# A change to a kernel

A Trainium2 kernel in raw Bass. Each change is traced through the code before it is run; then its result is given, and at the end why.

## The inputs

From the reference program:

~~~python
D_MODEL = 1024
BATCH = 1
SEQ = 256
DEPTH = 1
LRU_WIDTH = 1024
LRU_BLOCKS = 16
LRU_BLOCK_W = LRU_WIDTH // LRU_BLOCKS
CONV_WIDTH = 4
LRU_C = 8.0
HEAD_DIM = 64
N_Q_HEADS = 16
N_KV_HEADS = 4
Q_PER_KV = N_Q_HEADS // N_KV_HEADS
ATTN_WIDTH = N_Q_HEADS * HEAD_DIM
KV_WIDTH = N_KV_HEADS * HEAD_DIM
WINDOW = 128
BLOCK = 128
ROPE_THETA = 10000.0
D_FF = 2816
MACARON_SCALE = 0.5
NORM_EPS = 1e-6
MASK_VALUE = -1e30
IN_WIDTH = 2 * LRU_WIDTH + ATTN_WIDTH + 2 * KV_WIDTH + 2 * D_MODEL
IN_SPLITS = (
    LRU_WIDTH,
    2 * LRU_WIDTH,
    2 * LRU_WIDTH + ATTN_WIDTH,
    2 * LRU_WIDTH + ATTN_WIDTH + KV_WIDTH,
    2 * LRU_WIDTH + ATTN_WIDTH + 2 * KV_WIDTH,
    2 * LRU_WIDTH + ATTN_WIDTH + 2 * KV_WIDTH + D_MODEL,
)
DEPTH_2 = 2
CONV_WIDTH_2 = 512
CONV_GROUPS = 8
CONV_K = 3
MLA_HEADS = 8
MLA_Q_LORA = 256
MLA_KV_LORA = 128
MLA_NOPE = 64
MLA_ROPE = 32
MLA_V = 64
MLA_QK = MLA_NOPE + MLA_ROPE
DIL_PATTERNS = ((128, 1), (512, 4), (2048, 16))
DIL_HEADS = 8
def setup_inputs(seed=0):
    out = dict(first_inputs(seed))
    for name, value in second_inputs(seed + 1).items():
        if name != "x":
            out[name + "_2"] = value
    return out
def setup_inputs(seed=0):
    import zlib
    import numpy as np
    out = dict(_drawn_inputs(seed))
    spreads = {}
    factors = {'lru_b_a': 8.0,
     'lru_b_x': 8.0,
     'attn_sinks': 2.697,
     'ffn2_post_g': 3.133,
     'norm_g_2': 4.304,
     'b_gate_2': 4.319,
     'conv_b_2': 25.754,
     'q_a_norm_g_2': 8.0,
     'kv_a_norm_g_2': 8.0,
     'mla_q_norm_g_2': 8.0,
     'mla_k_norm_g_2': 8.0,
     'dil_q_norm_g_2': 30.447,
     'dil_k_norm_g_2': 30.14}
    for name, (base, spread) in spreads.items():
        noise = np.random.default_rng([zlib.crc32(name.encode()), seed]).standard_normal(out[name].shape)
        drawn = base * np.exp(spread * noise) if base else spread * noise
        out[name] = jnp.asarray(drawn.astype(out[name].dtype))
    for name, factor in factors.items():
        out[name] = (out[name] * factor).astype(out[name].dtype)
    return out
~~~

## The kernel

This version passes the check below. Parts that the changes do not touch are left out, as marked.

~~~python
import math
from contextlib import ExitStack
import concourse.bass as bass
import numpy as np
from concourse import mybir
F32 = mybir.dt.float32
F32R = mybir.dt.float32r
ALU = mybir.AluOpType
ACT = mybir.ActivationFunctionType
AX = mybir.AxisListType
P = 128
SEQ = 256
TOK = SEQ // P
D = 1024
KD = D // P
D_FF = 2816
FF_STEP = 256
FF_STEPS = D_FF // FF_STEP
# ... lines 19 to 24 stand in the diff
FFN_TAIL = 12864
BIG = 1e33
NEG = -1e30
HEAD = 64
HALF = HEAD // 2
Q_HEADS = 16
# ... lines 31 to 33 left out
MLA_HEADS = 8
NOPE = 64
# ... lines 36 to 54 left out
LAYER_CHUNKS = 22
# ... lines 56 to 68 left out
        at, after = layer_at(layer), layer_at(layer + 1)
# ... lines 70 to 78 left out
        at, s = min(free)
# ... lines 80 to 94 left out
B_CONVB, B_BA, B_BX, B_LAM, B_SINK = 56, 64, 72, 80, 88
N_B1 = B_SINK + Q_HEADS
L_NORM, L_CONVW, L_CONVB, L_QA, L_KVA, L_DQ, L_DK, L_GQ = 0, 8, 20, 24, 26, 27, 30, 33
L_GK = L_GQ + ROPE2
# ... lines 99 to 104 stand in the diff
    def __init__(self, eng, sem):
        self.eng, self.sem, self.n = eng, sem, 0
    def mark(self, ins):
        ins.then_inc(self.sem, 1)
# ... lines 109 to 131 left out
UNITS1 = [(qt, even_odd(heads)) for qt, heads in units_two_tiles(Q_HEADS)]
UNITS1_BY_DVE = 3
UNITS_MLA = units_two_tiles(MLA_HEADS)
UNITS_LAYER = len(UNITS_MLA) + len(DIL_UNITS)
def block_program(nc, x, x_feat, weights, consts, params1, gains, lru_w, layer_params, gate_bias, out):
    ctx = ExitStack()
    with ctx:
        def sb(name, shape, dt=F32, align=32):
            return ctx.enter_context(nc.sbuf_tensor(name, shape, dt, align_bytes=align))
        def sem(name):
            return ctx.enter_context(nc.semaphore(name))
        raw = sb("raw", [P, RAW, TILE])
        w_hi = sb("w_hi", [P, BASE_SLOTS, TILE], F32R, ROW)
        w_lo = sb("w_lo", [P, BASE_SLOTS, TILE], F32R, ROW)
        x_hi = sb("x_hi", [P, KD, SEQ], F32R, ROW)
        x_lo = sb("x_lo", [P, KD, SEQ], F32R, ROW)
# ... lines 148 to 151 left out
        res = sb("res", [P, TOK, D])
# ... lines 153 to 228 left out
        def slot(t):
            s = SLOT_OF[t]
            if s < BASE_SLOTS:
                return w_hi[:, s, :], w_lo[:, s, :]
            if s >= BASE_SLOTS + 4:
                return tail_hi[:, s - BASE_SLOTS - 4, :], tail_lo[:, s - BASE_SLOTS - 4, :]
            hi, lo, f = ((y2_hi, y2_lo, 4), (y2_hi, y2_lo, 0), (y1_hi, y1_lo, 4), (y1_hi, y1_lo, 0))[s - BASE_SLOTS]
            return [v[:, f:f + 4, :].rearrange("p f s -> p (f s)") for v in (hi, lo)]
        psum = ctx.enter_context(nc.psum_tensor("psum", [P, 8, 512], F32))
        def gate_bank(i, tok):
            return (0, 1, 3)[(2 * i + tok) % 3]
# ... lines 240 to 247 left out
        def sums_of(u):
            qt, heads = UNITS1[u]
            lo = qt * Q_HEADS + min(heads)
            return lo, lo + len(heads)
        def norm_count(n, tok, b):
            return 4 * n + 2 * tok + b + 1 if n else b + 1
        def hidden_count(f, i, toks):
            return (FF_STEPS + 1) * f + i + 1 + (toks[0] if len(toks) == 1 else 0)
        def pair(fill):
            return psum[:, 2 * (fill % 2):2 * (fill % 2) + 2, :]
# ... lines 258 to 263 left out
        def wide(b, n):
            return psum[:, b:8, :].rearrange("p b n -> p (b n)")[:, 0:n]
        HEAD_BANKS = [(6, 0, 0), (7, 4, 0), (6, 0, 1), (7, 4, 1)]
        def head_bank(e):
            bank, f0, tok = HEAD_BANKS[e]
            return (psum[:, bank, :].rearrange("p (f q) -> p f q", q=P),
                    (slice(None), slice(f0, f0 + 4), slice(tok * P, (tok + 1) * P)))
        raw_loaded = [sem(f"raw_loaded{i}") for i in range(RAW)]
# ... lines 272 to 274 left out
        hi_ready = sem("hi_ready")
        lo_ready = sem("lo_ready")
        weights_used = sem("weights_used")
# ... lines 278 to 283 stand in the diff
        gain_loaded = sem("gain_loaded")
        layer_loaded = sem("layer_loaded")
        bias_loaded = sem("bias_loaded")
        x_ready = sem("x_ready")
        x_stored = sem("x_stored")
# ... lines 289 to 298 left out
        norm_lo = sem("norm_lo")
# ... lines 300 to 328 left out
        conv_done = sem("conv_done")
        lru_loaded = sem("lru_loaded")
        gate_squashed = sem("gate_squashed")
# ... lines 332 to 337 stand in the diff
        decay_squared = sem("decay_squared")
        gelu_squared = sem("gelu_squared")
        gelu_arg = sem("gelu_arg")
# ... lines 341 to 392 left out
        def _(sp):
            for t in range(ALL_TILES):
                if t < KD // 2:
# ... lines 396 to 413 stand in the diff
            pool.wait_ge(power_set, 1)
            jobs = 0
            def inverse_root(at, n, width, done, factor=1.0):
                nonlocal jobs
                jobs = jobs + 1
                pool.tensor_scalar(mean[:, 0:n], squares[:, at:at + n],
                                   1.0 / (width * factor ** 2), EPS / factor ** 2,
                                   ALU.mult, ALU.add).then_inc(mean_ready, 1)
                pool.wait_ge(mean_ready, jobs)
                pool.tensor_tensor(rstd[:, at:at + n], mean[:, 0:n], power[:, 0:n], ALU.pow).then_inc(done, 1)
            def pre_root(n, tok):
                pool.wait_ge(squares_ready, TOK * n + tok + 1)
                inverse_root(tok, 1, D, rstd_ready)
                pool.wait_ge(rstd_ready, TOK * n + tok + 1)
            def post_root(n, tok):
                pool.wait_ge(post_squares, TOK * n + tok + 1)
                inverse_root(2 + tok, 1, D, post_rstd, (0.5, 1.0, 0.5)[n])
# ... lines 431 to 457 left out
        def _(act):
            step = Steps(act, act_step)
            next_tile = 0
# ... lines 461 to 466 stand in the diff
                nonlocal next_tile
                for _ in range(most):
                    if next_tile < ALL_TILES and FREE_AT[next_tile] <= done:
                        split_hi(next_tile)
                        next_tile += 1
            def pre_square(n, tok):
                if n == 0:
                    act.wait_ge(x_loaded[tok], 16)
                else:
                    act.wait_ge(x_ready, TOK * (n - 1) + tok + 1)
                junk = (probs, probs_t)[tok if n == 0 else 0][:, :] if n in (0, 2) else norm[:, tok, :]
                act.activation(junk, res[:, tok, :], ACT.Square,
                               accum_out=squares[:, tok:tok + 1]).then_inc(squares_ready, 1)
            def post_square(n, tok, last):
                if tok == 0:
                    act.wait_ge(first_rows_done, n + 1)
                else:
                    act.wait_ge(weights_used, last)
                act.activation(norm[:, tok, :], wide(4 + 2 * tok, D), ACT.Square,
                               accum_out=squares[:, 2 + tok:3 + tok]).then_inc(post_squares, 1)
            def x_copy(n, tok):
                for b in range(2):
                    act.wait_ge(norm_turned, 4 * (n - 1) + 2 * tok + b + 1)
                    act.activation(x_hi[:, 4 * b:4 * b + 4, tok * P:(tok + 1) * P],
                                   psum[:, 4 + 2 * tok + b, :].rearrange("p (k s) -> p k s", s=P), ACT.Copy
                                   ).then_inc(norm_hi, 1)
            def first_copy(q):
                act.wait_ge(feat_loaded[q], 16)
                for k in (2 * q, 2 * q + 1):
                    ins = act.activation(x_hi[:, k, :], first_feat(k), ACT.Copy, scale=first_gain[:, k:k + 1])
# ... lines 497 to 499 left out
            def bank_copies(dst, f0, src, scale, done):
                for b in range(2):
                    act.activation(dst[:, f0 + 2 * b:f0 + 2 * b + 2, :].rearrange("p f s -> p (f s)"),
                                   src[:, 512 * b:512 * (b + 1)], ACT.Copy, scale=scale).then_inc(done, 1)
# ... lines 504 to 507 left out
            def swish(f, i, tok, base):
                if tok == 0:
                    act.wait_ge(gate_done, FF_STEPS * f + i + 1)
                else:
                    act.wait_ge(weights_used, gate_tile(base, i) + 4)
                n = 2 * (FF_STEPS * f + i) + tok
                if i:
                    act.wait_ge(half_swish, n - 1)
                else:
                    act.wait_ge(scale_ready, 2 * (TOK * f + tok) + 1)
                act.activation(ff_t[:, tok, :], psum[:, gate_bank(i, tok), 0:FF_STEP], ACT.Tanh,
                               scale=ff_scale[:, tok:tok + 1]).then_inc(swish_tanh, 1)
            def hidden_copy(f, i, toks):
                act.wait_ge(hidden_turned, hidden_count(f, i, toks))
                cols = slice(toks[0] * P, (toks[-1] + 1) * P)
                h = 2 * (i % 2)
                act.activation(y1_hi[:, h:h + 2, cols], psum[:, 2, :].rearrange("p (a s) -> p a s", s=SEQ)[:, :, cols],
                               ACT.Copy).then_inc(hidden_hi, 1)
# ... lines 526 to 530 left out
            def ffn(f, base):
                if f == 1:
                    swish(1, 0, 0, base)
                    refill(base, 2)
                    x_copy(2, 1)
# ... lines 536 to 544 stand in the diff
                swish_first = f == 1
                if swish_first:
                    swish(f, 1, 0, base)
                if f == 0:
# ... lines 549 to 553 left out
                if not swish_first:
                    swish(f, 1, 0, base)
                    swish(f, 1, 1, base)
                refill(base + 7)
                if swish_first:
                    swish(f, 1, 1, base)
                refill(base + 8)
                hidden_copy(f, 1, (0, 1))
                refill(base + 9)
# ... lines 563 to 574 stand in the diff
                        refill(g + 5)
                    if f == 0 and i == 2:
                        act.dma_start(par, params1).then_inc(params_loaded, 16)
                    if f == 0 and i == 3:
# ... lines 579 to 587 left out
                swish(f, i, 0, base)
# ... lines 589 to 597 left out
                swish(f, i, 1, base)
# ... lines 599 to 614 left out
            def probs_copy(u):
                if u == 4:
                    return
                act.wait_ge(probs_turned, u)
                act.activation(probs_t[:, 0:512], psum[:, 4, :], ACT.Copy).then_inc(probs_act, 1)
            def chunk_done(at):
                act.wait_ge(weights_used, at)
# ... lines 622 to 637 left out
            act.activation(kv_tok, pair(F_KV), ACT.Copy).then_inc(act_freed, 1)
# ... lines 639 to 642 left out
            def scale_probs(u):
                act.wait_ge(sums_inverted, u - UNITS1_BY_DVE + 1)
                for lo, hi, col in rows1[u]:
                    ins = act.activation(probs[:, lo:hi], probs[:, lo:hi], ACT.Copy, scale=sum_recip[:, col:col + 1])
                ins.then_inc(probs_scaled, 1)
            def heads_copy(e):
                v, part = head_bank(e)
                act.wait_ge(values_ready, (1, 2, 4, 6)[e])
                act.activation(y2_hi[part], v, ACT.Copy).then_inc(heads_hi, 1)
# ... lines 652 to 676 left out
            for c in range(2, MIX_CHUNKS - 2):
# ... lines 678 to 693 left out
                if c in (2, 3):
                    h = c - 2
                    act.activation(q_tok[:, :, h * 512:(h + 1) * 512], pair(F_Q0 + h), ACT.Copy).then_inc(act_freed, 1)
# ... lines 697 to 708 left out
                if c == 6:
                    act.activation(gelu[:, 0:4, :], pair(F_GATE0).rearrange("p b (f s) -> p (b f) s", s=SEQ), ACT.Copy
# ... lines 711 to 720 left out
                if c == 5:
                    act.wait_ge(qk_turned, 2)
                    act.activation(k_t.rearrange("p a s -> p (a s)"), psum[:, 4, :], ACT.Copy).then_inc(k_copied, 1)
# ... lines 724 to 738 left out
                if c == 14:
                    act.wait_ge(merged_turned, 1)
                    bank_copies(x_hi, 0, wide(4, 1024), 0.5, merged_hi)
# ... lines 742 to 751 stand in the diff
                    act.wait_ge(conv_done, 2)
                    decay_tanh(c - 7)
                    decay(c - 7)
# ... lines 755 to 765 left out
            bank_copies(x_hi, 4, second_half(F_PA0), 0.5, merged_hi)
# ... lines 767 to 783 left out
            for l in range(LAYERS):
# ... lines 785 to 797 left out
                def dil_evict(j):
# ... lines 799 to 803 left out
                    act.activation(z, pair(fill_of(1 + j)), ACT.Copy).then_inc(act_freed, 1)
# ... lines 805 to 811 left out
                def dil_copy(j):
# ... lines 813 to 823 left out
                    act.activation(dst, turned, ACT.Copy, scale=gain).then_inc(dil_copied, 1)
                for c in range(1, LAYER_CHUNKS + 2):
# ... lines 826 to 833 left out
                    if c == 3:
# ... lines 835 to 839 left out
                        act.activation(mla_v.rearrange("p t (h n) -> p (t h) n", n=HEAD), up[:, :, NOPE:P],
                                       ACT.Copy).then_inc(up_copied, 1)
                    if c != 3 and c < LAYER_CHUNKS + 1:
                        chunk_done(t)
                    if c == 1:
# ... lines 845 to 851 left out
                        act.activation(z[:, :, 0:416], pair(0)[:, :, 0:416], ACT.Copy).then_inc(act_freed, 1)
# ... lines 853 to 860 left out
                    if c == 8:
                        act.activation(dil_v[:, 0, :, :], pair(fill_of(c - 1)), ACT.Copy).then_inc(act_freed, 1)
# ... lines 863 to 918 left out
                    if c == 2:
# ... lines 920 to 926 left out
                        for tok in range(TOK):
                            act.activation(qk[:, tok, 0:MLA_HEADS, :].rearrange("p h n -> p (h n)"),
                                           wide(2 * ((3 + tok) % 2), MLA_HEADS * QK), ACT.Copy).then_inc(act_freed, 1)
# ... lines 930 to 933 left out
                    if c == 17:
                        act.wait_ge(ya_ready, At(1, l, 1))
                        act.activation(y1_hi[:, 0:4, :], a_z, ACT.Copy, scale=0.5).then_inc(ya_hi, 1)
# ... lines 937 to 962 left out
        def _(dve):
            step = Steps(dve, dve_step)
            next_tile = 0
            def split_lo(t):
                hi, lo = slot(t)
                dve.wait_ge(hi_ready, t + 1)
                dve.tensor_tensor(lo, raw[:, t % RAW, :], hi.bitcast(F32), ALU.subtract).then_inc(lo_ready, 1)
            def refill(done, most=2):
                nonlocal next_tile
                for _ in range(most):
                    if next_tile < ALL_TILES and FREE_AT[next_tile] <= done:
                        split_lo(next_tile)
                        next_tile += 1
            def rest(out_, in_, scale, hi):
                return dve.scalar_tensor_tensor(out_, in_, scale, hi.bitcast(F32), ALU.mult, ALU.subtract)
            def bank_rests(lo, hi, f0, src, scale, copied, n, done):
                for b in range(2):
                    fs = slice(f0 + 2 * b, f0 + 2 * b + 2)
                    dve.wait_ge(copied, (n + (b + 1)))
                    rest(lo[:, fs, :].rearrange("p f s -> p (f s)"), src[:, 512 * b:512 * (b + 1)], scale,
                         hi[:, fs, :].rearrange("p f s -> p (f s)")).then_inc(done, 1)
# ... lines 984 to 987 left out
            def post_add(n, tok):
                dve.wait_ge(post_rstd, TOK * n + tok + 1)
                dve.scalar_tensor_tensor(res[:, tok, :], norm[:, tok, :], rstd[:, 2 + tok:3 + tok],
                                         res[:, tok, :], ALU.mult, ALU.add).then_inc(x_ready, 1)
            def pre_scale(n, tok):
                dve.wait_ge(pre_loaded[n], 16)
                if n == 2:
                    dve.wait_ge(x_ready, TOK * (n - 1) + tok + 1)
                    dve.tensor_tensor(norm[:, tok, :], res[:, tok, :], pre_rows[n], ALU.mult).then_inc(pre_scaled, 1)
# ... lines 997 to 1000 left out
            def x_rest(n, tok):
                for b in range(2):
                    part = (slice(None), slice(4 * b, 4 * b + 4), slice(tok * P, (tok + 1) * P))
                    dve.wait_ge(norm_hi, norm_count(n, tok, b))
                    dve.tensor_tensor(x_lo[part], psum[:, 4 + 2 * tok + b, :].rearrange("p (k s) -> p k s", s=P),
                                      x_hi[part].bitcast(F32), ALU.subtract).then_inc(norm_lo, 1)
            def first_rest(q):
                dve.wait_ge(norm_hi, norm_count(0, 0, q))
                for k in (2 * q, 2 * q + 1):
                    ins = rest(x_lo[:, k, :], first_feat(k), first_gain[:, k:k + 1], x_hi[:, k, :])
                ins.then_inc(norm_lo, 1)
# ... lines 1012 to 1017 left out
            def swiglu(f, i, toks):
                ff = (ff_a, ff_b)[i % 2]
                n = TOK * (FF_STEPS * f + i)
                for tok in toks:
                    dve.wait_ge(swish_tanh, n + tok + 1)
                    dve.scalar_tensor_tensor(ff[:, tok, :], ff_t[:, tok, :], 1.0, psum[:, gate_bank(i, tok), 0:FF_STEP],
                                             ALU.add, ALU.mult).then_inc(half_swish, 1)
                for tok in toks:
                    dve.wait_ge(half_swish, n + tok + 1)
                    if i == 0:
                        dve.wait_ge(scale_ready, 2 * (TOK * f + tok) + 2)
                    dve.scalar_tensor_tensor(ff[:, tok, :], ff[:, tok, :], ff_scale[:, TOK + tok:TOK + tok + 1],
                                             psum[:, gate_bank(i, tok), FF_STEP:2 * FF_STEP], ALU.mult, ALU.mult
                                             ).then_inc(hidden_ready, 1)
            def hidden_rest(f, i, toks):
                dve.wait_ge(hidden_hi, hidden_count(f, i, toks))
                cols = slice(toks[0] * P, (toks[-1] + 1) * P)
                h = 2 * (i % 2)
                dve.tensor_tensor(y1_lo[:, h:h + 2, cols],
                                  psum[:, 2, :].rearrange("p (a s) -> p a s", s=SEQ)[:, :, cols],
                                  y1_hi[:, h:h + 2, cols].bitcast(F32), ALU.subtract).then_inc(hidden_lo, 1)
            def ffn(f, base):
                if f == 1:
                    swiglu(1, 0, (0,))
                    x_rest(2, 1)
# ... lines 1043 to 1051 stand in the diff
                if f == 1:
                    swiglu(1, 1, (0,))
                if f == 0:
                    hidden_rest(0, 0, (0, 1))
# ... lines 1056 to 1059 left out
                if f == 0:
                    swiglu(0, 1, (0, 1))
                refill(base + 7)
                if f == 1:
                    swiglu(1, 1, (1,))
                refill(base + 8)
                hidden_rest(f, 1, (0, 1))
                refill(base + 9)
# ... lines 1068 to 1078 stand in the diff
                        refill(g + 5)
                    if f == 0 and i in (5, 6):
                        block1_constants(i - 5)
# ... lines 1082 to 1084 left out
                swiglu(f, i, (0,))
# ... lines 1086 to 1094 left out
                swiglu(f, i, (1,))
# ... lines 1096 to 1116 left out
            def probs_copy(u, blocks):
                dve.wait_ge(probs_turned, u)
                if u == 4:
                    dve.tensor_copy(probs_t[:, 0:512], psum[:, 4, :]).then_inc(probs_act, 1)
                n = (blocks - 4) * P
                dve.tensor_copy(probs_t[:, 512:512 + n], psum[:, 5, 0:n]).then_inc(probs_dve, 1)
# ... lines 1123 to 1187 left out
            def add_sinks(u):
                part = slice(*sums_of(u))
# ... lines 1190 to 1199 left out
            def heads_rest(e):
                v, part = head_bank(e)
# ... lines 1202 to 1213 left out
            def invert_sums(u):
                part = slice(*sums_of(u))
                add_sinks(u)
                dve.reciprocal(sum_recip[:, part], scores_sum[:, part]).then_inc(sums_inverted, 1)
# ... lines 1218 to 1228 left out
            def gelu_input(half):
                fs = slice(4 * half, 4 * half + 4)
                dve.wait_ge(gelu_squared, 1)
                dve.scalar_tensor_tensor(flat(lru_e[:, fs, :]), flat(lru_e[:, fs, :]), 1.0 / GELU_A,
                                         flat(gelu[:, fs, :]), ALU.add, ALU.mult).then_inc(gelu_arg, 1)
            def gelu_output(half):
                fs = slice(4 * half, 4 * half + 4)
                dve.wait_ge(gelu_tanh, 1)
                dve.scalar_tensor_tensor(flat(gelu[:, fs, :]), flat(lru_e[:, fs, :]), 1.0, flat(gelu[:, fs, :]),
                                         ALU.add, ALU.mult).then_inc(gelu_ready, 1)
            def gate_input(half):
                fs = slice(4 * half, 4 * half + 4)
                dve.wait_ge(*freed((F_I0, F_I1)[half]))
                step.mark(dve.scalar_tensor_tensor(flat(lru_i[:, fs, :]), flat(lru_i[:, fs, :]), 1.0,
                                                   flat(xc[:, fs, :]), ALU.add, ALU.mult))
            def gated(dst, gate, fill):
                return dve.scalar_tensor_tensor(dst, gate, 1.0, pair(fill), ALU.add, ALU.mult)
# ... lines 1246 to 1252 left out
            def gated_lru(h, at):
                dve.wait_ge(weights_used, at)
                gated(merged1[:, :, h * 512:(h + 1) * 512], gate_t[:, 0, :, h * 512:(h + 1) * 512], F_PL0 + h
                      ).then_inc(dve_freed, 1)
            def add_product1(h):
                part = slice(h * 512, (h + 1) * 512)
                dve.wait_ge(weights_used, MIX_AT + 4 * (14 + h))
                gated(merge_tmp1, gate_t[:, 1, :, part], F_PA0 + h).then_inc(dve_freed, 1)
                dve.wait_ge(*freed(F_PA0 + h))
                dve.tensor_tensor(merged1[:, :, part], merged1[:, :, part], merge_tmp1, ALU.add
                                  ).then_inc(merged_ready, 1)
# ... lines 1264 to 1270 stand in the diff
                    dve.tensor_scalar(flat(q_t[:, 4:8, :]), wide(6, 1024), HEAD ** -0.5, None, ALU.mult
                                      ).then_inc(q_copied_b, 1)
                if c in (10, 11):
# ... lines 1274 to 1284 left out
                if 0 <= u < len(UNITS1):
                    qt, heads = UNITS1[u]
# ... lines 1287 to 1294 left out
                    dve.tensor_tensor(over, sink, top, ALU.add).then_inc(max_ready, 1)
# ... lines 1296 to 1299 left out
                    rotate_q(0)
                if c == 6:
                    refill(t)
# ... lines 1303 to 1308 stand in the diff
                    rotate_q(1)
                    dve.sem_inc(rope_ready, 1)
                if c in (5, 6):
# ... lines 1312 to 1314 left out
                if c == 9:
                    dve.wait_ge(decay_squared, 1)
                    step.link(dve.scalar_tensor_tensor(flat(lru_e), flat(lru_e), 1.0, flat(lru_tl), ALU.add, ALU.mult))
# ... lines 1318 to 1340 left out
            bank_rests(x_lo, x_hi, 4, second_half(F_PA0), 0.5, merged_hi, 2, merged_lo)
# ... lines 1342 to 1359 left out
            for l in range(LAYERS):
# ... lines 1361 to 1371 left out
                def dil_sum(j):
                    dve.wait_ge(dil_squares, At(j + 1, l, 6))
                    at = 8 + 16 * (j % 2)
                    dve.tensor_reduce(squares[:, at:at + 16], probs[:, :].rearrange("p (h n) -> p h n", n=HEAD), AX.X,
                                      ALU.add).then_inc(dil_sums, 1)
# ... lines 1377 to 1397 left out
                def gate_heads(u, qt, gate, residues=1):
                    dve.wait_ge(values_ready, At(UB + u, l, UNITS_LAYER))
                    y, part = (v[:, :, qt * P:(qt + 1) * P].rearrange("p f (a r) -> p f r a", r=residues)
# ... lines 1401 to 1414 left out
                def add_product(m, h):
                    part = slice(h * 512, (h + 1) * 512)
                    dve.wait_ge(gate_squashed, At(2 * m + h + 1, l, GATE_CHUNKS))
                    fill = fill_of(LAYER_CHUNKS) + 2 * m + h
                    if m == 0:
                        gated(merged2[:, :, part], ga_t[:, 0, :, part], fill).then_inc(dve_freed, 1)
                        return
                    gated(merge_tmp2, ga_t[:, m, :, part], fill).then_inc(dve_freed, 1)
# ... lines 1423 to 1426 left out
                    for n in range(0, 512, 256):
                        half = merged2[:, :, h * 512 + n:h * 512 + n + 256]
                        dve.tensor_tensor(half, half, merge_tmp2[:, :, n:n + 256], ALU.add).then_inc(merged_ready, 1)
                UB = len(UNITS1)
                for c in range(1, LAYER_CHUNKS + 2):
# ... lines 1432 to 1440 left out
                    if c == 14:
                        dve.wait_ge(weights_used, t)
# ... lines 1443 to 1447 left out
                    if c == 15:
                        conv2((1, 2))
                        dve.wait_ge(weights_used, t)
# ... lines 1451 to 1461 left out
                    if 17 <= c <= 22:
# ... lines 1463 to 1465 left out
                        dve.wait_ge(weights_used, t)
# ... lines 1467 to 1471 left out
                    if c == 23:
                        dve.wait_ge(weights_used, t)
# ... lines 1474 to 1476 left out
                    if 0 <= u < UNITS_LAYER:
# ... lines 1478 to 1482 left out
                        else:
# ... lines 1484 to 1486 left out
                            for n, h in enumerate(heads):
                                part = slice(n * width, (n + 1) * width)
# ... lines 1489 to 1520 left out
                    if c == 4:
                        dve.wait_ge(mla_squares, At(1, l, 1))
                        dve.tensor_reduce(squares[:, 40:56], qk_sq[:, 0, :, :], AX.X, ALU.add).then_inc(mla_sums, 1)
                    if c == 9 + UNITS_LAYER:
                        gate_heads(UNITS_LAYER, 1, gate_of(1), STRIDE).then_inc(values_read, 1)
                    if c in (22, 23):
                        dve.wait_ge(weights_used, (t + 2))
# ... lines 1528 to 1540 left out
                    if c == 4:
                        dve.tensor_reduce(squares[:, 56:72], qk_sq[:, 1, :, :], AX.X, ALU.add).then_inc(mla_sums, 1)
# ... lines 1543 to 1547 left out
                    if c == 6:
                        for n, at in enumerate((L_GQ, L_GK)):
                            part = qk[:, :, n * MLA_HEADS:(n + 1) * MLA_HEADS, NOPE:]
# ... lines 1551 to 1574 left out
                dve.wait_ge(weights_used, t)
                add_product(1, 1)
                refill(t, 1)
                dve.wait_ge(weights_used, t + 2)
                add_product(2, 0)
                refill(t + 1)
                bank_rests(x_lo, x_hi, 0, wide(4, 1024), 0.5, merged_hi, At(4, l, 4), merged_lo)
                refill(t + 2)
                refill(t + 3)
                dve.wait_ge(weights_used, t + 4)
                add_product(2, 1)
                refill(t + 4)
                bank_rests(x_lo, x_hi, 4, second_half(fill_of(LAYER_CHUNKS) + 4), 0.5, merged_hi, At(6, l, 4),
# ... lines 1588 to 1590 left out
                dve.tensor_tensor(res[:, 0, :], res[:, 0, :], wide(4, D), ALU.add).then_inc(x_ready, 1)
                if l + 1 < LAYERS:
# ... lines 1593 to 1597 left out
                    dve.wait_ge(weights_used, t + 12)
                    dve.tensor_tensor(res[:, 1, :], res[:, 1, :], wide(6, D), ALU.add).then_inc(x_ready, 1)
                    refill(t + 9, 1)
                    pre_scale(4 + l, 1)
# ... lines 1602 to 1611 stand in the diff
        def _(pe):
            def high_rows(out_, lh, rh, start, skip=False):
                (l_hi, l_lo), (r_hi, _) = lh, rh
                pe.matmul(out_, l_hi, r_hi, start=start, stop=False, skip_group_check=skip)
                pe.matmul(out_, l_lo, r_hi, start=False, stop=False, skip_group_check=skip)
            def high_columns(out_, lh, rh, start, skip=False):
                (l_hi, _), (r_hi, r_lo) = lh, rh
                pe.matmul(out_, l_hi, r_hi, start=start, stop=False, skip_group_check=skip)
                pe.matmul(out_, l_hi, r_lo, start=False, stop=False, skip_group_check=skip)
            def rows_product(t, tok, xs, ks, width, out_of, first, last, rows=None):
                stride = max(width, 512)
                rows = rows or (lambda v, k: v[:, k, tok * P:(tok + 1) * P])
                parts = [(n0, min(n0 + 512, width), j, k) for n0 in range(0, width, 512) for j, k in enumerate(ks)]
                for n0, n1, j, k in parts:
                    lh = [rows(v, k) for v in xs]
                    rh = [w[:, j * stride + n0:j * stride + n1] for w in slot(t)]
                    high_rows(out_of(tok, n0, n1), lh, rh, first and j == 0)
                if tok == 0:
                    pe.wait_ge(lo_ready, t + 1)
                for n0, n1, j, k in parts:
                    ins = pe.matmul(out_of(tok, n0, n1), rows(xs[0], k),
                                    slot(t)[1][:, j * stride + n0:j * stride + n1], start=False,
                                    stop=last and j == len(ks) - 1)
                return ins
            def dense(t, xs, ks, width, out_of, first, last):
                pe.wait_ge(hi_ready, t + 1)
                for tok in range(TOK):
                    ins = rows_product(t, tok, xs, ks, width, out_of, first, last)
                ins.then_inc(weights_used, 1)
            def one_half(t, tok, xs, ks, width, out_of, first, last):
                if tok == 0:
                    pe.wait_ge(hi_ready, t + 1)
                ins = rows_product(t, tok, xs, ks, width, out_of, first, last)
                if tok:
                    ins.then_inc(weights_used, 1)
                return ins
            def dense_features(t, q, out_):
                parts = [(f, j) for f in range(4) for j in range(2)]
                pe.wait_ge(hi_ready, t + 1)
                for f, j in parts:
                    lh = [w[:, j * 512 + f * P:j * 512 + (f + 1) * P] for w in slot(t)]
                    rh = [v[:, 2 * q + j, :] for v in (x_hi, x_lo)]
                    high_columns(out_[:, f // 2, (f % 2) * SEQ:(f % 2 + 1) * SEQ], lh, rh,
                                 2 * q + j == 0 and f % 2 == 0, skip=True)
                pe.wait_ge(lo_ready, t + 1)
                for f, j in parts:
                    ins = pe.matmul(out_[:, f // 2, (f % 2) * SEQ:(f % 2 + 1) * SEQ],
                                    slot(t)[1][:, j * 512 + f * P:j * 512 + (f + 1) * P], x_hi[:, 2 * q + j, :],
                                    start=False, stop=2 * q + j == KD - 1, skip_group_check=True)
                ins.then_inc(weights_used, 1)
            def dense_strided(t, q, out_):
                pe.wait_ge(hi_ready, t + 1)
                for tok in range(TOK):
                    ins = rows_product(t, tok, (x_hi, x_lo), (2 * q, 2 * q + 1), 512,
                                       lambda tok_, n0, n1: out_[:, tok_, n0:n1], q == 0, q == 3,
                                       lambda v, k: strided(v[:, k, :])[:, tok, :])
                ins.then_inc(weights_used, 1)
            def turn(out_, in_):
                return pe.transpose(out_, in_, ident)
            def turn_norm(n, tok):
                pe.wait_ge(pre_scaled, TOK * (n - 1) + tok + 1)
                for k in range(KD):
                    ins = turn(psum[:, 4 + 2 * tok + k // 4, (k % 4) * P:(k % 4 + 1) * P],
# ... lines 1675 to 1677 left out
            def norm_product(n, t, tok, q, out_, width=512):
                pe.wait_ge(norm_lo, norm_count(n, tok, q // 2 if n else q))
                return one_half(t, tok, (x_hi, x_lo), (2 * q, 2 * q + 1), width, lambda tok_, n0, n1: out_[:, n0:n1],
                                q == 0, q == 3)
            def gate(f, i, tok, q):
                ins = norm_product(2 * f, gate_tile(At(FFN1_AT, f, FFN2_AT - FFN1_AT), i) + q, tok, q,
# ... lines 1684 to 1689 stand in the diff
                    pe.wait_ge(hidden_lo, hidden_count(f, i, (tok,) if last else (0, 1)))
                h = 2 * (i % 2)
                t = At(FFN1_AT, f, FFN2_AT - FFN1_AT) + (FFN_TILES - 2 if last else 6 * i + 8) + j
                ins = one_half(t, tok, (y1_hi[:, h:, :], y1_lo[:, h:, :]), (j,), D,
                               lambda tok_, n0, n1: wide(4 + 2 * tok_, D)[:, n0:n1], i == 0 and j == 0, last and j == 1)
                if last and tok == 0 and j == 1:
                    ins.then_inc(first_rows_done, 1)
            def turn_hidden(f, i, toks):
                for tok in toks:
                    pe.wait_ge(hidden_ready, TOK * (FF_STEPS * f + i) + tok + 1)
                    for j in range(2):
                        ins = turn(psum[:, 2, j * SEQ + tok * P:j * SEQ + (tok + 1) * P],
                                   (ff_a, ff_b)[i % 2][:, tok, j * P:(j + 1) * P])
                ins.then_inc(hidden_turned, 1)
            def ffn(f, first_piece):
# ... lines 1705 to 1710 stand in the diff
                    for q in range(4):
                        for tok in both:
                            if q == 0 and tok == 1:
# ... lines 1714 to 1812 left out
            def values1(u):
                qt, heads = UNITS1[u]
# ... lines 1815 to 1819 left out
                for s in range(qt + 1):
                    for i in range(2):
                        first = (i * (qt + 1) + s) * n
                        ins = pe.matmul(psum[i * HEAD:(i + 1) * HEAD, bank, at:at + n], v_cols(min(heads) + i, s),
                                        probs_t[:, first:first + n], start=s == 0, stop=s == qt)
                ins.then_inc(values_ready, 1)
            def out_products(t, turn_second, n, following):
                def out_of(h):
                    return lambda tok, n0, n1: psum[:, 4 + 2 * tok + h, :]
                def piece(j, tok):
                    h, k = PAIRED[j]
                    if tok == 0:
                        pe.wait_ge(merged_lo, n + k + 1)
                    return one_half(t + j, tok, (x_hi, x_lo), (2 * k, 2 * k + 1), 512, out_of(h), k == 0, k == 3)
                for j in range(3):
                    piece(j, 0)
                turn_second()
                piece(3, 0)
                piece(0, 1)
                for j in range(4, 8):
                    ins = piece(j, 0)
                ins.then_inc(first_rows_done, 1)
                for j in range(1, 7):
# ... lines 1843 to 1849 stand in the diff
                for f in range(4):
                    for tok in range(TOK):
                        ins = turn(out_[:, f * SEQ + tok * P:f * SEQ + (tok + 1) * P],
# ... lines 1853 to 1868 left out
            for c in range(2, MIX_CHUNKS - 1):
# ... lines 1870 to 1873 left out
                def unit_scores():
                    qt, heads = UNITS1[u]
# ... lines 1876 to 1933 left out
            for l in range(LAYERS):
# ... lines 1935 to 1944 left out
                def dil_items(qt, heads, g):
# ... lines 1946 to 1948 left out
                    for res in range(STRIDE if g else 1):
                        for n in [m + half * b for m in range(half) for b in range(2)]:
# ... lines 1951 to 1959 left out
                            if qt == 0:
                                out_ = parts[:, g - 1, :]
                            elif g == 1:
                                out_ = parts[:, 0::3, :]
                            else:
                                out_ = parts[:, 1:3, :].rearrange("p x a -> p (x a)")
# ... lines 1966 to 1983 left out
                def head_pair(h, qt, blocks, first):
                    out_ = psum[:, 6 + qt, (h // 2) * P:(h // 2 + 1) * P]
# ... lines 1986 to 1992 left out
                def dil_pair(h, qt, places):
                    out_ = psum[:, 6 + qt, (h // 2) * P:(h // 2 + 1) * P]
# ... lines 1995 to 2029 left out
                for c in range(2, LAYER_CHUNKS):
# ... lines 2031 to 2072 left out
                    if c == 2:
                        pe.wait_ge(*freed(1, l))
                        for tok in range(TOK):
                            if tok:
                                pe.wait_ge(*freed(2, l))
                            for k in range(2):
                                if tok == 0:
                                    pe.wait_ge(hi_ready, t + 5 + k)
# ... lines 2081 to 2084 left out
                                if tok:
                                    ins.then_inc(weights_used, 1)
# ... lines 2087 to 2089 left out
                def turn_merged(half):
                    out_ = second_half(fill_of(LAYER_CHUNKS) + 4) if half else wide(4, 1024)
# ... lines 2092 to 2117 left out
def weight_tiles(named):
    tiles = []
    def chunk(w, c0, width=512, ks=2):
        part = w[:, c0:c0 + width]
        if part.shape[1] < width:
            part = np.concatenate([part, np.zeros((part.shape[0], width - part.shape[1]), np.float32)], 1)
# ... lines 2124 to 2149 left out
    for at in (xbr, gate, g_lru, g_attn):
# ... lines 2151 to 2168 left out
        for at in [dq + 1024] + [dk + 512 * g for g in range(3)] + [dv + 512 * g for g in range(3)] + [
                b_z, c_z, a_c, a_x, a_b, a_z] + [gates + 512 * g for g in range(GATE_CHUNKS)]:
# ... lines 2171 to 2189 left out
    at = C_DIL
# ... lines 2191 to 2200 left out
    for at, half in ((C_ROPE1, HALF), (C_ROPE2, ROPE2 // 2)):
# ... lines 2202 to 2208 left out
def kernel(**inputs):
# ... lines 2210 to 2220 left out
    for a, name in enumerate(("lru_w_a", "lru_w_x")):
        w = named[name][0]
        for f in range(KD):
            for i in range(2):
                part = slice(HEAD * i, HEAD * (i + 1))
# ... lines 2226 to 2251 left out
~~~

## The check

Each version is built for the chip and then run in the instruction-level simulator with its race detector on. The run must end, and the outputs must be finite and agree with the reference within bounds. A version can fail by a data race, a semaphore race, a deadlock, NaN or inf, wrong values, a read of memory that it has not written, or a refusal by the build. The simulator fills memory that was never written with NaN and refuses most reads of bytes that still belong to an earlier tile.

## Change 1, to the kernel above

~~~diff
--- before.py
+++ after.py
@@ -19,6 +19,7 @@
 LAYERS = 2
 TILE = 1024
 RAW = 4
+HALVED = 2
 BASE_SLOTS = 4
 TAIL_SLOTS = 4
 ROW = 2048
@@ -99,6 +100,7 @@
 L_GCOL = L_GK + ROPE2
 N_LP = L_GCOL + 2
 GATE_CHUNKS = 6
+LAST_PARTS = (slice(0, 512), slice(512, 768), slice(768, 1024))
 def At(base, layer=0, per=0):
     return base + layer * per
 class Steps:
@@ -278,6 +280,8 @@
         x_loaded = [sem(f"x_loaded{i}") for i in range(TOK)]
         feat_loaded = [sem(f"feat_loaded{i}") for i in range(KD // 2)]
         first_gain_loaded = sem("first_gain_loaded")
+        half_loaded = [sem(f"half_loaded{i}") for i in range(HALVED)]
+        half_hi = sem("half_hi")
         ident_loaded = sem("ident_loaded")
         params_loaded = sem("params_loaded")
         small_loaded = sem("small_loaded")
@@ -332,6 +336,7 @@
         q_copied_b = sem("q_copied_b")
         sink_done = sem("sink_done")
         half_swish = sem("half_swish")
+        last_columns = sem("last_columns")
         ri_ready = sem("ri_ready")
         tl_ready = sem("tl_ready")
         decay_ready = sem("decay_ready")
@@ -396,18 +401,21 @@
                     sp.dma_start(first_pair(t), x_feat[t, :, :]).then_inc(feat_loaded[t], 16)
                 if t >= RAW:
                     sp.wait_ge(lo_ready, t - RAW + 1)
-                sp.dma_start(raw[:, t % RAW, :], weights[t, :, :]).then_inc(raw_loaded[t % RAW], 16)
+                if t < HALVED:
+                    sp.dma_start(raw[:, t, 0:TILE // 2], weights[t, :, 0:TILE // 2]).then_inc(half_loaded[t], 16)
+                    sp.dma_start(raw[:, t, TILE // 2:], weights[t, :, TILE // 2:]).then_inc(raw_loaded[t], 16)
+                else:
+                    sp.dma_start(raw[:, t % RAW, :], weights[t, :, :]).then_inc(raw_loaded[t % RAW], 16)
                 if t == 3:
                     for tok in range(TOK):
                         sp.dma_start(res[:, tok, :], x[tok * P:(tok + 1) * P, :]).then_inc(x_loaded[tok], 16)
             done = TOK * (2 + LAYERS)
             sp.wait_ge(x_ready, done + 1)
             sp.dma_start(out[0:P, :], res[:, 0, :]).then_inc(x_stored, 16)
-            for h in range(2):
-                part = slice(512 * h, 512 * (h + 1))
-                sp.wait_ge(x_ready, done + 2 + h)
+            for n, part in enumerate(LAST_PARTS):
+                sp.wait_ge(x_ready, done + 2 + n)
                 sp.dma_start(out[P:2 * P, part], res[:, 1, part]).then_inc(x_stored, 16)
-            sp.wait_ge(x_stored, 16 * 3)
+            sp.wait_ge(x_stored, 16 * (1 + len(LAST_PARTS)))
         @block.gpsimd
         def _(pool):
             pool.memset(power[:, :], -0.5).then_inc(power_set, 1)
@@ -461,6 +469,12 @@
             def split_hi(t):
                 if FREE_AT[t]:
                     act.wait_ge(weights_used, FREE_AT[t])
+                if t < HALVED:
+                    act.wait_ge(half_loaded[t], 16)
+                    act.activation(slot(t)[0][:, 0:TILE // 2], raw[:, t, 0:TILE // 2], ACT.Copy).then_inc(half_hi, 1)
+                    act.wait_ge(raw_loaded[t], 16)
+                    act.activation(slot(t)[0][:, TILE // 2:], raw[:, t, TILE // 2:], ACT.Copy).then_inc(hi_ready, 1)
+                    return
                 act.wait_ge(raw_loaded[t % RAW], 16 * (t // RAW + 1))
                 act.activation(slot(t)[0], raw[:, t % RAW, :], ACT.Copy).then_inc(hi_ready, 1)
             def refill(done, most=2):
@@ -536,9 +550,10 @@
                     load_gain(2)
                     load_layer(0)
                     load_pre(3)
+                if f == 0:
+                    refill(base + 1, 1)
+                    swish(0, 0, 0, base)
                 refill(base + 1)
-                if f == 0:
-                    swish(0, 0, 0, base)
                 refill(base + 2)
                 swish(f, 0, 1, base)
                 refill(base + 4)
@@ -563,12 +578,13 @@
                 for i in range(2, FF_STEPS - 1):
                     g = gate_tile(base, i)
                     late = f == 0 and i < 4
-                    for j in range(3 if late else 4):
+                    ahead = 2 if late else 4
+                    for j in range(ahead):
                         refill(g + j)
                     for tok in range(TOK):
                         swish(f, i, tok, base)
-                    if late:
-                        refill(g + 3)
+                    for j in range(ahead, 4):
+                        refill(g + j)
                     refill(g + 4)
                     hidden_copy(f, i, (0, 1))
                     if i < FF_STEPS - 2:
@@ -742,10 +758,11 @@
                 if 0 <= u < len(UNITS1):
                     exps(At(u + 1), rows1[u])
                     sink_part(u)
+                if c in (10, 11):
+                    scale_probs(u)
                 refill(t + 2)
                 if c == 9:
                     heads_copy(1)
-                if UNITS1_BY_DVE <= u < len(UNITS1):
                     scale_probs(u)
                 refill(t + 3)
                 if c in (7, 8):
@@ -1043,9 +1060,10 @@
                     swish_scales(1, 1)
                     refill(base, 2)
                     refill(base, 2)
+                if f == 0:
+                    refill(base + 1, 1)
+                    swiglu(0, 0, (0,))
                 refill(base + 1)
-                if f == 0:
-                    swiglu(0, 0, (0,))
                 refill(base + 2)
                 swiglu(f, 0, (1,))
                 refill(base + 4)
@@ -1068,11 +1086,12 @@
                 for i in range(2, FF_STEPS - 1):
                     g = gate_tile(base, i)
                     late = f == 0 and i < 4
-                    for j in range(3 if late else 4):
+                    ahead = 2 if late else 4
+                    for j in range(ahead):
                         refill(g + j)
                     swiglu(f, i, (0, 1))
-                    if late:
-                        refill(g + 3)
+                    for j in range(ahead, 4):
+                        refill(g + j)
                     refill(g + 4)
                     hidden_rest(f, i, (0, 1))
                     if i < FF_STEPS - 2:
@@ -1264,7 +1283,7 @@
             for c in range(2, MIX_CHUNKS - 2):
                 t = At(MIX_AT + 4 * c)
                 u = c - 6
-                if 0 <= u - 1 < len(UNITS1):
+                if 0 <= u - 1 < len(UNITS1) and c not in (11, 12):
                     probs_copy(At(u), 8)
                 if c == 5:
                     dve.wait_ge(qk_turned, 1)
@@ -1303,6 +1322,8 @@
                 if c in (10, 11):
                     lru_scan(c - 10)
                 refill(t + 1)
+                if c in (10, 11):
+                    probs_copy(At(u + 1), 8)
                 if c == 14:
                     bank_rests(x_lo, x_hi, 0, wide(4, 1024), 0.5, merged_hi, 0, merged_lo)
                 if c == 4:
@@ -1602,10 +1623,12 @@
                     for j in range(10, 12):
                         refill(t + j, 1)
                 else:
-                    for h in range(2):
-                        part = slice(512 * h, 512 * (h + 1))
-                        dve.wait_ge(weights_used, t + (10, 12)[h])
-                        dve.tensor_tensor(res[:, 1, part], res[:, 1, part], psum[:, 6 + h, :], ALU.add
+                    for n, part in enumerate(LAST_PARTS):
+                        if n == 1:
+                            dve.wait_ge(last_columns, 1)
+                        else:
+                            dve.wait_ge(weights_used, t + (12 if n else 10))
+                        dve.tensor_tensor(res[:, 1, part], res[:, 1, part], wide(6, D)[:, part], ALU.add
                                           ).then_inc(x_ready, 1)
                 step.restart()
         @block.tensor
@@ -1684,6 +1707,23 @@
                                    psum[:, gate_bank(i, tok), :])
                 if tok == 0 and q == 3:
                     ins.then_inc(gate_done, 1)
+            def first_gate(q):
+                pe.wait_ge(half_hi, q + 1)
+                pe.wait_ge(norm_lo, norm_count(0, 0, q))
+                w_hi_, w_lo_ = slot(q)
+                for j in range(2):
+                    if j:
+                        pe.wait_ge(hi_ready, q + 1)
+                    k = 2 * q + j
+                    for tok in range(TOK):
+                        lh = [v[:, k, tok * P:(tok + 1) * P] for v in (x_hi, x_lo)]
+                        high_rows(psum[:, gate_bank(0, tok), :], lh, (w_hi_[:, j * 512:(j + 1) * 512], None), k == 0)
+                pe.wait_ge(lo_ready, q + 1)
+                for tok in range(TOK):
+                    for j in range(2):
+                        ins = pe.matmul(psum[:, gate_bank(0, tok), :], x_hi[:, 2 * q + j, tok * P:(tok + 1) * P],
+                                        w_lo_[:, j * 512:(j + 1) * 512], start=False, stop=False)
+                ins.then_inc(weights_used, 1)
             def down(f, i, tok, j):
                 last = i == FF_STEPS - 1
                 if j == 0:
@@ -1705,6 +1745,9 @@
                 both = (0, 1)
                 if f == 0:
                     for q in range(4):
+                        if q < HALVED:
+                            first_gate(q)
+                            continue
                         for tok in both:
                             gate(0, 0, tok, q)
                     pe.wait_ge(ident_loaded, 16)
@@ -1843,7 +1886,18 @@
                     piece(j, 1)
                 if following is not None:
                     turn_norm(following, 0)
-                piece(7, 1)
+                    piece(7, 1)
+                    return
+                w_hi_, w_lo_ = slot(t + 7)
+                for n, at in enumerate((0, 256)):
+                    out_ = psum[:, 7, at:at + 256]
+                    for j in range(2):
+                        lh = [v[:, 6 + j, P:2 * P] for v in (x_hi, x_lo)]
+                        high_rows(out_, lh, (w_hi_[:, j * 512 + at:j * 512 + at + 256], None), False, skip=n > 0)
+                    for j in range(2):
+                        ins = pe.matmul(out_, x_hi[:, 6 + j, P:2 * P], w_lo_[:, j * 512 + at:j * 512 + at + 256],
+                                        start=False, stop=j == 1, skip_group_check=n > 0)
+                    ins.then_inc(weights_used if n else last_columns, 1)
             def turn_merged1(half):
                 pe.wait_ge(merged_ready, half + 1)
                 out_ = second_half(F_PA0) if half else wide(4, 1024)
~~~

### Trace

1. Hunks in order.
 a. Constants `HALVED = 2` and `LAST_PARTS` (columns 0:512, 512:768, 768:1024).
 b. New semaphores `half_loaded[0..1]`, `half_hi`, `last_columns`.
 c. SP: tiles 0 and 1 load into `raw` as two half DMAs. The last rows go out as three stores, and the final wait becomes 16*4.
 d. ACT `split_hi`: tiles 0 and 1 are copied in two halves.
 e. ACT and DVE `ffn`: for f == 0, one refill, then the first swish/swiglu, then more refills. The late loops (i = 2, 3) make two refills ahead instead of three.
 f. ACT mix loop: `scale_probs` moves earlier for c = 10, 11.
 g. DVE mix loop: `probs_copy` for c = 11, 12 moves into c = 10, 11.
 h. DVE tail: three residual adds, the middle one gated by `last_columns`.
 i. PE: new `first_gate(q)` for q = 0, 1.
 j. PE `out_products`: with `following is None`, `piece(7, 1)` becomes two 256-column halves of bank 7.

2. Half loads. For t = 0 the first DMA writes `raw[:, 0, 0:512]` and adds 16 to `half_loaded[0]`; the second writes 512:1024 and adds 16 to `raw_loaded[0]`. Tile 4 reuses slot 0, and its ACT wait is 16 * (4 // 4 + 1) = 32, which is still 16 from tile 0 plus 16 from tile 4. Could a different DMA meet the wait of 16? Tile 4's load waits `lo_ready` >= 1, which follows tile 0's split, so no. Each half has its own semaphore, so the Trainium skill's DMA warning about two transfers in flight sharing a semaphore is not met here. Closed.

3. `split_hi` for t = 0: wait `half_loaded[0]` 16, copy columns 0:512, `half_hi` = 1; wait `raw_loaded[0]` 16, copy 512:1024, `hi_ready` = 1. `split_lo(0)` waits only `hi_ready` >= 1 yet reads all of `raw` and `hi`. Is the first half ordered before it? The `hi_ready` increment sits on the later of two instructions in ACT's strict FIFO, and ACT had itself waited for `half_loaded[0]` earlier. Closed. The counts on `hi_ready` stay one per tile.

4. `first_gate(0)`: wait `half_hi` 1 and `norm_lo` for q = 0. For j = 0, k = 0 it reads `w_hi_[:, 0:512]`, written by the first half copy; for tok 0 and 1 it writes banks `gate_bank(0, 0)` = 0 and `gate_bank(0, 1)` = 1. The first `l_hi` matmul has start = True and the second start = False. For j = 1 the wait is `hi_ready` 1, and columns 512:1024 are read. Then `lo_ready` 1, four matmuls on `w_lo_`, and one `weights_used` increment. For q = 1, k = 2 and 3, start is False. Each bank sees one start, so no second group clears it. Tiles q = 2, 3 take the old path; `gate_done` still rises at q == 3, tok 0. `weights_used` rises once per tile, as `one_half` did. Closed.

5. `ffn` refills with f == 0. `swish(0, 0, 0)` waits `gate_done` 1, which needs tiles 0 to 3 split. The start-up splits are left out, so whether tile 3 is always split before that point cannot be fully read; one refill still stands ahead of it on both engines. For i = 2, `down` uses `6 * i + 8`, so gate 2 takes four tiles just before its own down tiles. `swish(f, 2, 1)` waits for `weights_used` g + 4, hence tiles up to g + 3. With at least the four base slots, refills through g + 1 admit tiles up to about g + 4. No printed line shows a cycle. Left at that.

6. `scale_probs`. Before: u = 3, 4, 5, at c = 9, 10, 11. After: the remaining `scale_probs(u)` line is indented under `if c == 9:`, giving u = 3; `c in (10, 11)` gives u = 4, 5. Same three units, and `exps` and `sink_part` of the same unit precede them. Coverage closes, provided `len(UNITS1)` is 6; that fits 16 one-block heads and 16 two-block heads packed eight blocks to a unit.

7. `probs_copy` on DVE. Old: c = 11 gave `At(5)`, c = 12 gave `At(6)`. New: c = 10 gives `At(u + 1)` = 5, c = 11 gives 6. The counts agree. The question is whether DVE now waits for `probs_turned` 5 before doing work that unit 4's turn needs. That turn follows `scale_probs(4)`, which waits `sums_inverted` 2, set by `invert_sums(4)` on DVE. The call of `invert_sums` is in lines left out: it may come before the new call or after it. In the second place DVE would wait on itself. The printed lines do not decide it, so it remains a possibility only.

8. Tail stores. SP waits `x_ready` done + 2, + 3, + 4 for three parts; DVE increments once per part. Four stores of 16 meet 64. Shapes agree: `wide(6, D)[:, part]` is 512, 256, 256 columns over banks 6 and 7. Columns 512:768 are bank 7, columns 0:256; columns 768:1024 are bank 7, columns 256:512. Closed for SP.

9. PE tail. `piece(7, 1)` formerly wrote bank 4 + 2 + h for its h. The new code uses bank 7 and blocks 6 + j, so it assumes `PAIRED[7]` is (1, 3). The old DVE waits agree: bank 6 at t + 10, bank 7 only at t + 12, so the last two pieces belong to h = 1. Weight columns `j * 512 + at` with at = 0, 256 and width 256 stay inside the tile. Tile readiness was waited for in `piece(7, 0)`. Every matmul has start False, so the bank's bits are not cleared. Values close.

10. Order between PE and DVE on bank 7. For n = 0, four `high_rows` matmuls and two `w_lo_` matmuls write `psum[:, 7, 0:256]`; the last does `last_columns` += 1. PE has no wait after it: n = 1 immediately issues six matmuls into `psum[:, 7, 256:512]`, on the same 128 partitions. DVE at n == 1 does `dve.wait_ge(last_columns, 1)` and reads `wide(6, D)[:, 512:768]`, which is bank 7, columns 0:256. Can the two be in bank 7 together? The wait is met exactly when the second half starts, and nothing on PE holds that half until DVE has read. The bytes are disjoint, but the Trainium skill's PSUM page says two engines in one bank and one 32-partition quadrant at once collide even at disjoint columns, that hardware does not arbitrate, and that colliding reads return wrong data. All four quadrants are shared here.

11. Could another dependency separate them? DVE's part 0 needs only t + 10, six matmuls of the first half and an earlier piece before the end, so DVE is likely idle at `last_columns`. Six 256-column matmuls then run while DVE's 256-column read starts. The old code read bank 6 while PE wrote bank 7, and read bank 7 only after t + 12. Elsewhere two engines use one bank only with an order: ACT's `hidden_copy` precedes DVE's `hidden_rest` through `hidden_hi`. No line orders the new pair.

12. Forecast. The unordered access to bank 7 is shown by printed lines and does not depend on left-out code. The DVE wait in step 7 could hang earlier but rests on unseen placement. The first-tile halving and the output stores close. The expected failure is a PSUM bank conflict in the last residual adds, between PE's n = 1 matmuls and DVE's read of columns 512:768.

Verdict before the run: it fails with a data race (chance of passing: 27 in 100).

### Result

The version failed with a data race.

~~~text
PsumBankConflict: PSUM bank conflict (core 0): DVE READ(psum) and the earlier PE WRITE(psum) both use PSUM bank 7, partitions 0-31, and nothing orders them: the earlier instruction is PE instruction #6880 and engine DVE is only synchronized with PE instructions through #6874.
Prior Instruction I-13598 :  PE Matmult out=[dt.float32@psum_set+3840:[[4096, 128], [1, 256]]] in=[dt.float32r@y2_lo_set+768:[[2048, 128], [1, 256]], dt.float32r@x_hi_set+1920:[[2048, 128], [1, 128]]] start_tensor_calc=False stop_tensor_calc=True tile_size=(128, 128) tile_position=(0, 0)  update:S[weights_used]++1
Current Instruction I-5250 : DVE TensorTensor wait:S[last_columns]>=1 out=[dt.float32@res_set+1536:[[2048, 128], [1, 256]]] in=[dt.float32@res_set+1536:[[2048, 128], [1, 256]], dt.float32@psum_set+3584:[[4096, 128], [1, 256]]] op=AluOpType.add  update:S[x_ready]++1
~~~

## Trying a fix

Step 10 found this: DVE's read at `psum_set+3584`, synchronized through PE #6874 by `last_columns`, meets #6880, the last of six n = 1 matmuls, at +3840 in bank 7. PE must await that read; delaying DVE to `t + 12` would cancel the early add.

~~~diff
--- before.py
+++ after.py
@@ -1891,4 +1891,6 @@
                 w_hi_, w_lo_ = slot(t + 7)
                 for n, at in enumerate((0, 256)):
+                    if n:
+                        pe.wait_ge(x_ready, TOK * (2 + LAYERS) + 3)
                     out_ = psum[:, 7, at:at + 256]
                     for j in range(2):
~~~

DVE raises `x_ready` to 9 for the first rows, 10 for bank 6 and 11 for columns 512:768, so PE's wait for 11 puts the read before the n = 1 writes. The final add still waits for `t + 12`. No cycle shows, since DVE needs only `t + 10` and `last_columns` before 11. The remaining risk is a PSUM group check on the half-bank read, or a later fault that the conflict hid. Chance of passing: 88 in 100.

The patched version passed the check.

The pass confirms that making PE wait for `x_ready` 11 orders DVE's read of columns 512:768 before the n = 1 matmuls, and that neither the group check nor a later fault stopped the run; the patched version was not run on a chip. Before 11 DVE also makes the first-rows add that raises `x_ready` to 9, and the wait ahead of that add stands in lines left out, so "only" said too much; the pass shows that no deadlock came of it. The patch cures the fault and keeps both column halves, `last_columns` and the three stores. It gives up the overlap of the middle add with the last six matmuls. No other printed place needs mending.

## Why change 1 failed

The rule comes from the message and from the Trainium skill's PSUM page: two engines in one bank and one 32-partition quadrant need ordering, even on disjoint columns. The kernel before the change read bank 7 only after `(10, 12)[h]`, when all of bank 7 was written.

A chip would be harmed where the accesses overlap: that page says the hardware raises `PSUM_COLLISION` without stalling, and colliding reads mostly get wrong data. Not run on a chip.

The trace in hindsight. Step 10 decided it, with step 11 showing that no other wait separates the pair. Step 5 has one false clause: it puts gate 2's four tiles just before its own down tiles. `6 * i + 8` starts down 0 at tile 8, which leaves tiles 4 to 7 for gate 1, so gate 2's tiles stand before down 1's and down 2 follows gate 3. The verdict does not rest on that clause. Step 3 closed on ACT's FIFO order for the first half copy. Steps 5 and 7 rested on left-out lines, and step 5's reach of the refills was a guess. The patched version keeps the halved loads, `first_gate`, the moved refills and the moved `probs_copy`, so the deadlock feared in step 7 does not occur, nor does step 5's doubt, as far as that simulator check goes.

To carry over. When a PSUM result is split by columns so that another engine can start early, check whether the producer still writes the same bank and quadrant after the new semaphore rises, with nothing that holds those writes until the read is done; disjoint columns do not separate the engines.
